# A change to a kernel

A Trainium2 kernel in Tile. Each change is traced through the code before it is run; then its result is given, and at the end why.

## The inputs

From the reference program:

~~~python
D_MODEL = 1024
BATCH = 1
SEQ = 256
DEPTH = 2
CHUNK = 64
Q_BLOCK = 128
N_MEM = 256
EPS = 1e-6
F32 = jnp.float32
GLA_HEADS = 4
GLA_DK = 32
GLA_DV = 64
GLA_GATE_RANK = 16
GLA_GATE_TAU = 16.0
GLA_QK = GLA_HEADS * GLA_DK
GLA_V = GLA_HEADS * GLA_DV
S5_GROUPS = 16
S5_GROUP_CH = 16
S5_STATE = 64
S5_WIDTH = S5_GROUPS * S5_GROUP_CH
S5_DT_MIN = 1e-3
S5_DT_MAX = 1e-1
FOX_HEADS = 8
FOX_DH = 64
FOX_W = FOX_HEADS * FOX_DH
XA_HEADS = 4
XA_DH = D_MODEL // XA_HEADS
D_FF = 2816
N_BRANCH = 3
IN_SIZES = (GLA_QK, GLA_QK, GLA_V, GLA_V, GLA_GATE_RANK, S5_WIDTH, FOX_W, FOX_W, FOX_W, FOX_HEADS, N_BRANCH * D_MODEL)
D_IN = GLA_QK + GLA_QK + GLA_V + GLA_V + GLA_GATE_RANK + S5_WIDTH + 3 * FOX_W + FOX_HEADS + N_BRANCH * D_MODEL
kernel_name = 'hybrid_gla_s5_fox_macaron_sandwich'
~~~

The reference program's inputs, by name, type and shape:

~~~text
x: float32 [1, 256, 1024]
mem: float32 [1, 256, 1024]
ffn1_pre_g: float32 [2, 1024]
ffn1_w_gu: float32 [2, 1024, 5632]
ffn1_w_down: float32 [2, 2816, 1024]
ffn1_post_g: float32 [2, 1024]
mix_pre_g: float32 [2, 1024]
w_in: float32 [2, 1024, 5656]
gla_gate_w: float32 [2, 16, 128]
gla_gate_b: float32 [2, 128]
gla_norm_g: float32 [2, 256]
w_gla_up: float32 [2, 256, 1024]
s5_a_re: float32 [2, 16, 64]
s5_a_im: float32 [2, 16, 64]
s5_log_dt: float32 [2, 16]
s5_b_re: float32 [2, 16, 64, 16]
s5_b_im: float32 [2, 16, 64, 16]
s5_c_re: float32 [2, 16, 16, 64]
s5_c_im: float32 [2, 16, 16, 64]
s5_d: float32 [2, 256]
s5_glu_w: float32 [2, 256, 256]
s5_glu_b: float32 [2, 256]
w_s5_up: float32 [2, 256, 1024]
fox_f_b: float32 [2, 8]
w_fox_up: float32 [2, 512, 1024]
w_mix_out: float32 [2, 1024, 1024]
mix_post_g: float32 [2, 1024]
xa_pre_g: float32 [2, 1024]
xa_mem_g: float32 [2, 1024]
xa_w_q: float32 [2, 1024, 1024]
xa_w_kv: float32 [2, 1024, 2048]
xa_w_o: float32 [2, 1024, 1024]
xa_post_g: float32 [2, 1024]
ffn2_pre_g: float32 [2, 1024]
ffn2_w_gu: float32 [2, 1024, 5632]
ffn2_w_down: float32 [2, 2816, 1024]
ffn2_post_g: float32 [2, 1024]
~~~

## The kernel

This version passes the check below. Parts that the changes do not touch are left out, as marked.

~~~python
import math
from contextlib import ExitStack
import concourse.bass as bass
import concourse.tile as tile
from concourse import mybir
from concourse._compat import with_exitstack
F32 = mybir.dt.float32
F32R = mybir.dt.float32r
BF16 = mybir.dt.bfloat16
I32 = mybir.dt.int32
AF = mybir.ActivationFunctionType
ALU = mybir.AluOpType
AX = mybir.AxisListType
PSUM = bass.MemoryType.PSUM
L, D, SEQ, NMEM, DFF = 2, 1024, 256, 256, 2816
KT = D // 128
NFT = DFF // 128
EPS = 1e-6
NEG = -3.0e38
TWO_PI_A = 6.28125
TWO_PI_B = float.fromhex("0x1.fb4p-10")
TWO_PI_C = 2.0 * math.pi - TWO_PI_A - TWO_PI_B
ROUND = 12582912.0
E_F32 = 2.7182817459106445
E_REL = math.log(math.e / E_F32)
PI_IN = 3.1415925
WB = 7
WF = 5
HALF = 1024
WARM = 6
TAIL = 5
C_ID, C_FM, C_P2, C_HM, C_END = 0, 128, 512, 520, 524
PASSES = ((0, 0), (0, 1), (1, 0))
def full(t):
    return t if isinstance(t, bass.AP) else t[:]
def halves(ap):
    return [ap[:, n * 512:(n + 1) * 512] for n in range(2)]
def two(ap):
    return full(ap).rearrange("p (a b) -> p a b", a=2)
class Trunk:
    def __init__(self, ctx, tc, a):
        self.tc, self.nc, self.a = tc, tc.nc, a
        nc = self.nc
        self.per = ctx.enter_context(tc.tile_pool(name="per", bufs=1))
        self.wp = ctx.enter_context(tc.tile_pool(name="wp", bufs=WB, reuse_waits="tile"))
        self.mm = ctx.enter_context(tc.tile_pool(name="mm", bufs=4, space=PSUM))
        self.pa = ctx.enter_context(tc.tile_pool(name="pa", bufs=1, space=PSUM))
        self.dr = ctx.enter_context(tc.tile_pool(name="dr", bufs=2, space=bass.MemoryType.DRAM))
        self.tasks, self.credit, self.eager = [], 0.0, False
        per = self.per
        self.x = per.tile([128, 2, D], F32, name="x")
        self.cst = per.tile([128, C_END], F32, name="cst")
        self.mhalf = per.tile([128, 8], F32, name="mhalf")
        self.ebase = per.tile([128, 8], F32, name="ebase")
        self.er = per.tile([128, 8, 64], F32, name="er")
        self.ei = per.tile([128, 8, 64], F32, name="ei")
        self.rho = per.tile([128, 8, 64], F32, name="rho")
        self.col = per.tile([128, 40], F32, name="col")
        self.ident = self.cst[:, C_ID:C_ID + 128]
        self.fmask = self.cst[:, C_FM:C_FM + 384]
        self.pow2 = self.cst[:, C_P2:C_P2 + 8]
    def make_plan(self, depth):
        a = self.a
        self.plan, self.parts = [], []
        def add(ap, n=2048):
            for c in range(0, n, HALF):
                self.plan.append(ap[:, c:min(c + HALF, n)])
        def ffn(l, i):
            gu, dn = a[f"ffn{i}_gu"], a[f"ffn{i}_dn"]
            q = 0
            for j in range(NFT):
                add(gu[l, j])
                if j >= 4 and j % 2 == 0:
                    n = min(q + 2, NFT - TAIL)
                    for k in range(q, n):
# ... lines 76 to 89 left out
            def gate(b, c):
                add(a["w_cols"][l, 6 + 4 * b + c])
            def up(b, c):
                if b == 2:
                    add(a["w_fup"][l, c], 1024)
                else:
                    add(a["w_up"][l, b, c], 512)
# ... lines 97 to 119 left out
    def house(self, homes):
        at = self.parts.pop(0)
        for n, home in enumerate(homes):
            self.homes[at - len(homes) + n] = home
    def room(self, lag=0):
        return self.n_split < len(self.plan) and (self.n_split in self.homes or self.n_ring < WB - lag)
    def fetch(self, upto):
        while self.n_dma < min(upto, len(self.plan)):
            src = self.plan[self.n_dma]
            wf = self.wp.tile([128, HALF], F32, tag="wf", name="wf", bufs=WF)
            n = src.shape[1]
            self.nc.sync.dma_start(wf[:, 0:n], src)
            self.raw[self.n_dma] = (wf, n)
            self.n_dma += 1
    def split_next(self, eng=None, defer=False):
# ... lines 135 to 142 left out
        else:
            self.n_ring += 1
            h = self.wp.tile([128, HALF], F32R, tag="wh", name="wh")
            lo = self.wp.tile([128, HALF], F32R, tag="wl", name="wl")
# ... lines 147 to 151 left out
    def ahead(self, lag=1):
        while self.room(lag):
            self.split_next()
    def take(self):
        while self.n_split <= self.n_take:
            self.split_next()
        self.n_take += 1
        return self.ready.pop(self.n_take - 1)
    def free(self, n=1):
        for _ in range(n):
            self.n_ring -= self.n_free not in self.homes
            self.n_free += 1
    def start(self, gen, first=False):
        t = [gen, 0]
        self.tasks.insert(0 if first else len(self.tasks), t)
        return t
    def run_tasks(self, share=1.0):
        self.credit += share
        if self.credit < 1.0:
            return
        self.credit -= 1.0
        for t in list(self.tasks):
            t[1] -= 1
            if t[1] <= 0:
                try:
                    t[1] = next(t[0]) or 1
                except StopIteration:
                    self.tasks.remove(t)
    def finish(self, t):
        if t in self.tasks:
            for _ in t[0]:
                pass
            self.tasks.remove(t)
    def tick(self):
        if not self.eager:
            self.ahead()
        self.rest()
    def rest(self, share=1.0):
        self.run_tasks(share)
        if self.eager:
            self.ahead()
    def split(self, h, lo, src, eng=None, vector=False, defer=False):
        h = full(h)
        if vector:
            self.nc.vector.tensor_copy(h, src)
        else:
            self.nc.scalar.copy(h, src)
        def low():
            (eng or self.nc.vector).tensor_tensor(full(lo), src, h.bitcast(F32), op=ALU.subtract)
        if defer:
            return low
        low()
    def split_ps(self, h, lo, ps):
        h, src = full(h), full(ps)
        if len(h.shape) == 3:
            src = src.rearrange("p (a b) -> p a b", a=h.shape[1])
        self.split(h, lo, src)
    def mm3(self, out, lhs, rhs, start, stop):
        for n, (i, j) in enumerate(PASSES):
            self.nc.tensor.matmul(out, lhsT=lhs[i], rhs=rhs[j], start=start and n == 0, stop=stop and n == 2)
    def gain(self, src):
        g = self.per.tile([128, D], F32, tag="gain", name="gain", bufs=2)
        self.nc.sync.dma_start(g, src.partition_broadcast(128))
        return g
    def gains(self, *names):
        yield 4
        self.gp, *gn = [self.gain(src) for src in names]
        self.gn = gn[0] if gn else None
    def bank(self):
        return self.mm.tile([128, 512], F32, tag="mm", name="mm")
    def pbank(self, i):
        return self.pa.tile([128, 512], F32, tag=f"pa{i}", name="pa")
    def xt(self):
        h = self.per.tile([128, KT, 256], F32R, tag="xth", name="xth")
        lo = self.per.tile([128, KT, 256], F32R, tag="xtl", name="xtl")
        return h, lo
    def proj_cols(self, xt):
        xh, xl = xt
        ps = self.bank()
        for n in range(2):
            h, lo = self.take()
            for k in range(4):
                kk = 4 * n + k
                for i in range(2):
                    w = slice(k * 256 + i * 128, k * 256 + i * 128 + 128)
                    self.mm3(ps[:, i * 256:(i + 1) * 256], (h[:, w], lo[:, w]), (xh[:, kk, :], xl[:, kk, :]),
                             kk == 0 and i == 0, kk == KT - 1 and i == 1)
            self.free()
            if n == 0:
# ... lines 241 to 260 left out
    def head(self, width):
# ... lines 262 to 264 left out
        def go(t, xt, *hooks):
            tk = slice(t * 128, (t + 1) * 128)
            c = 0
            for g in range(2):
                order = ((0, 0), (0, 1), (1, 0), (0, 2), (1, 2), (1, 1)) if g == 0 else (
                    (0, 0), (1, 0), (0, 1), (1, 1), (0, 2), (1, 2))
                for m, (i, n) in enumerate(order):
                    a, b = PASSES[n]
                    for k in range(kc):
                        kk = ((2 * g + i) * kc + k) % KT
                        out = ps[t] if width == 512 else ps[g][:, t * 256:(t + 1) * 256]
                        first = m == 0 and k == 0 and (g == 0 or width == 256)
                        last = m == 5 and k == kc - 1 and (g == 1 or width == 256)
                        for at, hook in hooks:
                            if c == at:
# ... lines 280 to 284 left out
    def acc_banks(self):
        return [[self.pbank(2 * t + n) for n in range(2)] for t in range(2)]
    def rows(self, banks, w, lhs, k, nk, t, ns=(0, 1)):
        tk = slice(t * 128, (t + 1) * 128)
        for n in ns:
            c = slice(n * 512, (n + 1) * 512)
            self.mm3(banks[t][n], (lhs[0][:, tk], lhs[1][:, tk]), (w[0][:, c], w[1][:, c]), k == 0, k == nk - 1)
    def rows_step(self, banks, lhs, k0, nk):
        for i in range(len(lhs)):
            w = self.take()
            for t in range(2):
                self.rows(banks, w, lhs[i], k0 + i, nk, t)
            self.free()
            self.tick()
    def tail(self, banks, lhs, k0, nk):
        n_last = nk - k0
        w = [self.take() for _ in range(n_last)]
        def go(t, *hooks):
            for n in range(2):
                for i in range(n_last):
                    for c, hook in hooks:
                        if c == n_last * n + i:
                            hook()
                    self.rows(banks, w[i], lhs[i], k0 + i, nk, t, (n,))
        return go, n_last
    def work(self):
        return self.per.tile([128, D], F32, tag="nw", name="nw", bufs=2)
    def sumsq(self, src, n, f=1.0):
        s = self.per.tile([128, 1], F32, tag=f"ss{n}", name="ss", bufs=4)
        jk = self.per.tile([128, 512], BF16, tag="junk", name="junk")
        self.nc.scalar.activation(jk, src, AF.Square, scale=math.sqrt(f / D), accum_out=s)
        return s
    def rstd(self, ss, eps):
        v = self.per.tile([128, 1], F32, tag="rv", name="rv", bufs=2)
        r = self.per.tile([128, 1], F32, tag="rr", name="rr", bufs=2)
        self.nc.vector.tensor_scalar(v, ss[0], ss[1], eps, op0=ALU.add, op1=ALU.add)
        self.nc.gpsimd.tensor_tensor(r, v, self.mhalf[:, 0:1], op=ALU.pow)
        return r
# ... lines 323 to 325 left out
        def square(n):
            ss.append(self.sumsq(banks[n], n, f))
        def times(n):
            self.nc.vector.tensor_tensor(halves(yg)[n], banks[n], halves(g)[n], op=ALU.mult)
        def second():
            square(1)
            r = self.rstd(ss, f * EPS)
            times(1)
            return yg, r
        return square, times, second
    def post2(self, t, yg, r):
        for o, xx in zip(halves(yg), halves(self.x[:, t])):
            self.nc.vector.scalar_tensor_tensor(xx, o, r, xx, op0=ALU.mult, op1=ALU.add)
    def pre1(self, src, g):
        i, gg = halves(src), halves(g)
        r = self.rstd([self.sumsq(x, n) for n, x in enumerate(i)], EPS)
        return i, gg, r
    def pre2(self, x, g, r):
        hn = self.work()
        for o, i, gg in zip(halves(hn), x, g):
            self.nc.vector.scalar_tensor_tensor(o, i, r, gg, op0=ALU.mult, op1=ALU.mult)
        return hn
    def turn(self, hn, q):
        ps = self.bank()
        for i in range(4):
            k = q * 4 + i
            self.nc.tensor.transpose(ps[:, i * 128:(i + 1) * 128], hn[:, k * 128:(k + 1) * 128], self.ident)
        return ps
    def pre3(self, t, q, ps, xt, vector=False):
        s = (slice(None), slice(q * 4, q * 4 + 4), slice(t * 128, (t + 1) * 128))
        self.split(xt[0][s], xt[1][s], ps[:].rearrange("p (a b) -> p a b", a=4), vector=vector)
    def turned(self, t, hn, xt):
        for q, ps in enumerate([self.turn(hn, q) for q in range(2)]):
            self.pre3(t, q, ps, xt)
# ... lines 360 to 371 left out
        def turn(t, q):
            self.pre3(t, q, self.turn(st[t], q), xt)
        def early():
            self.post2(0, *y0)
            h0 = self.pre1(self.x[:, 0], gpre)
            st["p1"] = self.post1(banks[1], gpost, half)
            st["p1"][0](0)
            st[0] = self.pre2(*h0)
            st["p1"][1](0)
            turn(0, 0)
# ... lines 382 to 386 left out
        def late():
            self.post2(1, *y1)
            st[1] = self.pre2(*self.pre1(self.x[:, 1], gpre))
# ... lines 390 to 403 left out
    def store(self, banks, tail):
        nc, out = self.nc, self.a["out"]
        for t in range(2):
            tail[0](t)
            square, times, second = self.post1(banks[t], self.gp, True)
            square(0)
            times(0)
            y, r = second()
            for n, (o, xx) in enumerate(zip(halves(y), halves(self.x[:, t]))):
                nc.vector.scalar_tensor_tensor(xx, o, r, xx, op0=ALU.mult, op1=ALU.add)
                nc.sync.dma_start(out[t * 128:(t + 1) * 128, n * 512:(n + 1) * 512], xx)
    def first(self, g, width):
        V = self.nc.vector
# ... lines 417 to 419 left out
        def factor(t):
            x = halves(self.x[:, t])
            ss = [self.sumsq(x[0], 0)]
            if t == 0:
                ss.append(self.per.tile([128, 1], F32, tag="ss1", name="ss", bufs=4))
                jk = halves(hn[1])[1]
                V.scalar_tensor_tensor(jk, x[1], 1.0 / D, x[1], op0=ALU.mult, op1=ALU.mult, accum_out=ss[1])
            else:
                ss.append(self.sumsq(x[1], 1))
            r[t] = self.rstd(ss, EPS)
        def times(t, n):
            V.scalar_tensor_tensor(halves(hn[t])[n], halves(self.x[:, t])[n], r[t], g[n], op0=ALU.mult, op1=ALU.mult)
# ... lines 432 to 445 left out
        def early():
            self.pre3(1, 0, self.turn(hn[1], 0), xt)
            times(1, 1)
# ... lines 449 to 454 left out
    def ffn(self, xt, ps, pool, extra=None):
        nc = self.nc
        hs = [None] * NFT
        def two_halves():
            t = pool.tile([128, 2, HALF], F32R, tag="e0", name="we")
            return t[:, 0], t[:, 1]
        self.house((two_halves, lambda: [pool.tile([128, HALF], F32R, tag=n, name="we") for n in ("e1", "e2")]))
        def split_h(j, src):
            hh = pool.tile([128, 256], F32R, tag="hh", name="hh", bufs=6)
            hl = pool.tile([128, 256], F32R, tag="hl", name="hl", bufs=6)
            self.split(hh, hl, src)
            hs[j] = (hh, hl)
        def act(gate, up, n):
            sil = pool.tile([128, n], F32, tag=f"sil{n}", name="sil", bufs=2)
            nc.scalar.activation(sil, gate, AF.Silu)
            h = pool.tile([128, n], F32, tag=f"h{n}", name="h", bufs=2)
            nc.vector.tensor_tensor(h, sil, up, op=ALU.mult)
            return h
        def first_tiles():
            for j, p in enumerate(ps):
                h = [act(p[:, t * 256:t * 256 + 128], p[:, t * 256 + 128:t * 256 + 256], 128) for t in range(2)]
                yield 2
                pt = self.bank()
                for t in range(2):
                    nc.tensor.transpose(pt[:, t * 128:(t + 1) * 128], h[t], self.ident)
                split_h(j, pt[:, 0:256])
        self.start(first_tiles())
        acc = None
        q = 0
        for j in range(2, NFT):
            p = self.proj_cols(xt)
            split_h(j, act(p[:, 0:256], p[:, 256:512], 256))
            self.run_tasks()
            if extra is not None and j == 3:
                self.start(extra())
            if j >= 4 and j % 2 == 0:
                if acc is None:
                    acc = self.acc_banks()
# ... lines 493 to 496 left out
    def s5_setup(self, l, pool):
        nc, a = self.nc, self.a
        V, G, S, T = nc.vector, nc.gpsimd, nc.scalar, nc.tensor
        col = self.col
        nc.sync.dma_start(col, a["cols"][l])
        ct = pool.tile([128, 2, 8, 32], F32, tag="ct", name="ct")
        nc.sync.dma_start(ct, a["s5_ct"][l])
        bt = pool.tile([128, 2, 8, 32], F32, tag="bt", name="bt")
        nc.sync.dma_start(bt, a["s5_bt"][l])
        n = [0]
        def t8(*shape):
            n[0] += 1
            return pool.tile([128] + list(shape or (8,)), F32, tag=f"s{n[0]}", name=f"s{n[0]}")
        def tt(o, x, y, op, eng=V):
            eng.tensor_tensor(o, x, y, op=op)
            return o
        def exp1(x):
            e, c = t8(), t8()
            G.tensor_tensor(e, self.ebase, x, op=ALU.pow)
            V.tensor_scalar(c, x, E_REL, 1.0, op0=ALU.mult, op1=ALU.add)
            return e, c
# ... lines 518 to 540 left out
        S.activation(sh, r, AF.Sin, scale=0.5)
# ... lines 542 to 585 left out
        def times(x, k, m):
            return x.unsqueeze(2).to_broadcast([128, 8, m, 32]), k.rearrange("p k j -> p j k").unsqueeze(
                3).to_broadcast([128, 8, m, 32])
        wa = pool.tile([128, 2, 8, 4, 32], F32, tag="e0", name="wa")
        w1, w2 = [pool.tile([128, 8, 4, 32], F32, tag=n, name=n) for n in ("e1", "e2")]
        a3, b3 = w1[:, :, 0:3], w2[:, :, 0:3]
        for i in range(2):
            S.copy(wa[:, i, :, 3], bt[:, i])
            tt(a3, *times(bt[:, 0], (ar, ai)[i][:, 1:4], 3), ALU.mult)
            tt(b3, *times(bt[:, 1], (ai, ar)[i][:, 1:4], 3), ALU.mult)
# ... lines 596 to 598 left out
        m2 = self.m2 = self.per.tile([128, 2, 8, 128], F32, tag="m2", name="m2")
        m3 = self.m3 = self.per.tile([128, 2, 8, 4, 32], F32, tag="m3", name="m3")
        m1 = self.m1 = self.per.tile([128, 8, 4, 32], F32, tag="m1", name="m1")
        V.memset(m1, 0.0)
        yield 2
        for i in range(2):
            for q in range(2):
# ... lines 606 to 608 left out
                for j in range(4):
                    T.transpose(ps[:, j * 128:(j + 1) * 128], wa[:, i, 4 * q + j].rearrange("p k h -> p (k h)"), self.ident)
                S.copy(m2[:, i, 4 * q:4 * q + 4], ps[:].rearrange("p (a b) -> p a b", a=4))
                yield
            tt(m3[:, i], (w1, w2)[i], (w2, w1)[i], (ALU.add, ALU.subtract)[i])
            yield
        hk = pool.tile([128, 8, 4, 32], F32, tag="hk", name="hk")[0:32]
# ... lines 616 to 623 left out
        dd = pool.tile([128, 8, 32], F32, tag="dd", name="dd")[0:32]
        tt(dd, self.ident[0:32, 0:32].unsqueeze(1).to_broadcast([32, 8, 32]),
           col[0:32, 32:40].unsqueeze(2).to_broadcast([32, 8, 32]), ALU.mult)
        tt(hk[:, :, 3], hk[:, :, 3], dd, ALU.add)
        for s in range(4):
            S.copy(m1[32 * s:32 * s + 32, :, 0:4 - s], hk[:, :, s:4])
        yield
        er, ei = self.er, self.ei
        V.memset(er[:, :, 0:1], 1.0)
        V.memset(ei[:, :, 0:1], 0.0)
        for k in range(6):
            m = 1 << k
            cb = cs[:, k + 2, :].unsqueeze(2).to_broadcast([128, 8, m])
            sb = sn[:, k + 2, :].unsqueeze(2).to_broadcast([128, 8, m])
            lo, hi = slice(0, m), slice(m, 2 * m)
            y1, y2 = u1[:, :, lo], u2[:, :, lo]
            tt(y1, er[:, :, lo], cb, ALU.mult)
            tt(y2, ei[:, :, lo], sb, ALU.mult)
            tt(er[:, :, hi], y1, y2, ALU.subtract)
            tt(y1, er[:, :, lo], sb, ALU.mult)
            tt(y2, ei[:, :, lo], cb, ALU.mult)
            tt(ei[:, :, hi], y1, y2, ALU.add)
            if k % 2:
                yield
    def gla_gates(self, l, psm, com, pool):
        nc, a, col = self.nc, self.a, self.col
        V, S = nc.vector, nc.scalar
        def tl(shape, name):
            return pool.tile(shape, F32, tag=name, name=name)
        z, gd = self.gz, tl([128, 256], "dg")[0:16]
        S.copy(gd, psm[0:16, 0:256])
        S.activation(z[32:40, 256:512], psm[32:40, 0:256], AF.Identity, bias=col[32:40, 5:6])
        yield
        pz = self.pbank(0)
        nc.tensor.matmul(pz[:, 0:256], lhsT=self.gw, rhs=gd, start=True, stop=True)
        S.activation(z[:, 0:256], pz[:, 0:256], AF.Identity, bias=col[:, 4:5])
        zz = self.per.tile([128, D], F32, tag="gain", name="zz", bufs=2)
        ze, zu, zl = zz[:, 0:512], zz[:, 512:1024], tl([128, 512], "zl")
        self.zeu = ze, zu
        S.activation(ze, z, AF.Abs)
        S.activation(ze, ze, AF.Exp, scale=-1.0)
        V.tensor_scalar(z, z, 0.0, None, op0=ALU.min)
        yield
        V.tensor_scalar(zu, ze, 1.0, None, op0=ALU.add)
        S.activation(zl, zu, AF.Ln)
        V.scalar_tensor_tensor(zu, zu, -1.0, ze, op0=ALU.add, op1=ALU.subtract)
        yield
        V.tensor_tensor(z, z, zl, op=ALU.subtract)
        V.tensor_tensor(z, z, zu, op=ALU.add)
        g = tl([128, 256], "g")
        V.tensor_tensor_scan(g, self.scan0, z[:, 0:256], 0.0, op0=ALU.mult, op1=ALU.add)
        yield
        self.fc = com.tile([128, 256], F32, tag="fc", name="fc")
        V.tensor_tensor_scan(self.fc[32:40], self.scan0[32:40, 1:2].to_broadcast([8, 256]), z[32:40, 256:512], 0.0,
                             op0=ALU.mult, op1=ALU.add)
        eg, ieg, dg = tl([128, 256], "eg"), tl([128, 256], "ieg"), tl([128, 256], "dg")
        S.activation(eg, g, AF.Exp, scale=1.0 / 16.0)
        S.activation(ieg, g, AF.Exp, scale=-1.0 / 16.0)
        g3 = g[:].rearrange("p (c i) -> p c i", c=4)
        V.tensor_tensor(dg[:].rearrange("p (c i) -> p c i", c=4), g3[:, :, 63:64].to_broadcast([128, 4, 64]), g3,
                        op=ALU.subtract)
        S.activation(dg, dg, AF.Exp, scale=1.0 / 16.0)
        self.ge = (eg, ieg, dg)
    def gla(self, l, psm, vg, sgg, com, pool):
        yield from self.gla_gates(l, psm, com, pool)
        yield
        qs, ks = self.qk
        nc, ident = self.nc, self.ident
        V, S, G, T = nc.vector, nc.scalar, nc.gpsimd, nc.tensor
        eg, ieg, kd = self.ge
        def tl(shape, name):
            return pool.tile(shape, F32, tag=name, name=name)
        hm = self.cst[:, C_HM:C_HM + 4]
        kie, keg, ae = tl([128, 256], "g"), self.zeu[0][:, 0:256], tl([128, 3], "ae")
        V.tensor_tensor(kd, ks, kd, op=ALU.mult)
        V.tensor_tensor(kie, ks, ieg, op=ALU.mult)
        V.tensor_tensor(keg, ks, eg, op=ALU.mult)
        S.copy(ae, eg[:, 63:255:64])
        yield 2
        pkt = self.pbank(1)
        for t in range(2):
            T.transpose(pkt[:, t * 128:(t + 1) * 128], kd[:, t * 128:(t + 1) * 128], ident)
        kdt = tl([128, 512], "zl")[:, 0:256].rearrange("p (a b) -> p a b", a=2)
        S.copy(kdt, two(pkt[:, 0:256]))
        yield
        qb = []
        for e in (eg, ieg):
            V.tensor_tensor(e, qs, e, op=ALU.mult)
            qb.append(self.per.tile([128, 4, 256], F32, tag="nw", name="qb", bufs=2))
            V.tensor_tensor(qb[-1], e[:].unsqueeze(1).to_broadcast([128, 4, 256]),
                            hm.unsqueeze(2).to_broadcast([128, 4, 256]), op=ALU.mult)
            yield
        qf = eg
        asel = two(self.zeu[1])
        for pr in range(2):
            at = self.pbank(pr)
            for c in (2 * pr, 2 * pr + 1):
                o = slice(64 * (c % 2), 64 * (c % 2) + 64)
                cc = slice(c * 64, c * 64 + 64)
                for i, k in ((0, kie), (1, keg)):
                    T.matmul(at[o, i * 256:(i + 1) * 256], lhsT=k[:, cc], rhs=qb[i][:, :, cc], start=True, stop=True)
            S.copy(asel[:, pr], at[:, 256:512])
            V.copy_predicated(asel[:, pr], self.gmask, at[:, 0:256])
            yield
        st = [self.zeu[0][:, 0:256], self.zeu[0][:, 256:512], tl([128, 256], "g")]
        pds = self.pbank(0), self.pbank(1)
        for c in range(3):
            r = slice(64 * (c % 2), 64 * (c % 2) + 64)
            T.matmul(pds[c % 2][:, (c // 2) * 256:(c // 2) * 256 + 256], lhsT=kdt[r, c // 2], rhs=vg[r, c // 2],
                     start=True, stop=True)
        hm = hm.unsqueeze(2).to_broadcast([128, 4, 64])
        for c in range(3):
            s4 = st[c].rearrange("p (h e) -> p h e", h=4)
            V.tensor_tensor(s4, pds[c % 2][:, (c // 2) * 256:(c // 2) * 256 + 256].rearrange("p (h e) -> p h e", h=4), hm,
                            op=ALU.mult)
            if c:
                V.scalar_tensor_tensor(st[c], st[c - 1], ae[:, c:c + 1], st[c], op0=ALU.mult, op1=ALU.add)
        po = self.pbank(3)
        ggain = tl([128, 256], "scan0")
        nc.sync.dma_start(ggain, self.a["gla_norm_g"][l].partition_broadcast(128))
        yield
        for c in range(4):
            r = slice(64 * (c % 2), 64 * (c % 2) + 64)
            o = po[r, (c // 2) * 256:(c // 2) * 256 + 256]
            if c:
                T.matmul(o, lhsT=qf[:, c * 64:c * 64 + 64], rhs=st[c - 1], start=True, stop=False)
            for h in range(4):
                e = slice(h * 64, h * 64 + 64)
                T.matmul(o[:, e], lhsT=asel[r, c // 2, e], rhs=vg[r, c // 2, e], start=c == 0,
                         stop=c == 0 or h == 3)
            if c == 1:
                yield
        osq, on = tl([128, 512], "zl"), self.zeu[0]
        o8 = osq[:].rearrange("p (a b) -> p a b", a=8)
        S.activation(osq, po, AF.Square)
        ov, orr = tl([128, 8], "ov"), tl([128, 8], "orr")
        V.tensor_tensor(sgg, sgg, ggain[:].unsqueeze(1).to_broadcast([128, 2, 256]), op=ALU.mult)
        V.tensor_reduce(ov, o8, axis=AX.X, op=ALU.add)
        V.tensor_scalar(ov, ov, 1.0 / 64.0, EPS, op0=ALU.mult, op1=ALU.add)
        G.tensor_tensor(orr, ov, self.mhalf, op=ALU.pow)
        yield
        V.tensor_tensor(o8, po[:].rearrange("p (a b) -> p a b", a=8), orr[:].unsqueeze(2).to_broadcast([128, 8, 64]),
                        op=ALU.mult)
        V.scalar_tensor_tensor(on, osq, 0.5, sgg[:].rearrange("p a b -> p (a b)"), op0=ALU.mult, op1=ALU.mult)
        yield 2
        pot = self.pbank(3)
        for t in range(2):
            for k in range(2):
                T.transpose(pot[:, k * 256 + t * 128:k * 256 + t * 128 + 128],
                            on[:, t * 256 + k * 128:t * 256 + k * 128 + 128], ident)
        goh = com.tile([128, 2, 256], F32R, tag="goh", name="goh")
        gol = com.tile([128, 2, 256], F32R, tag="gol", name="gol")
        self.split_ps(goh, gol, pot)
        self.gla_out = (goh, gol, 2)
    def s5(self, l, com):
        nc, u4 = self.nc, self.u4
        V, S, T = nc.vector, nc.scalar, nc.tensor
        m1, m2, m3 = self.m1, self.m2, self.m3
        er, ei, rho = (x[:].rearrange("p j c -> p (j c)") for x in (self.er, self.ei, self.rho))
        def tt(o, x, y, op):
            V.tensor_tensor(o, x, y, op=op)
        yield 6
        vr, vi = self.bank(), self.bank()
        for i, v in enumerate((vr, vi)):
            for j in range(8):
                T.matmul(v[:, j * 64:(j + 1) * 64], lhsT=m2[:, i, j], rhs=u4[:, j], start=j == 0, stop=j == 7)
        z = self.per.tile([128, 2, 512], F32, tag="gain", name="z5", bufs=2)
        w = com.tile([128, 512], F32, tag="w5", name="w5")
        tt(z[:, 0], vr, er, ALU.mult)
        tt(w, vi, ei, ALU.mult)
        tt(z[:, 0], z[:, 0], w, ALU.add)
        yield
        tt(z[:, 1], vi, er, ALU.mult)
        tt(w, vr, ei, ALU.mult)
        tt(z[:, 1], z[:, 1], w, ALU.subtract)
        py = self.pbank(2)
        for j in range(8):
            T.matmul(py[:, j * 64:(j + 1) * 64], lhsT=m1[:, j].rearrange("p k h -> p (k h)"), rhs=u4[:, j],
                     start=j == 0, stop=False)
        yield
        for i in range(2):
            V.tensor_tensor_scan(z[:, i], rho, z[:, i], 0.0, op0=ALU.mult, op1=ALU.add)
        xs = self.per.tile([128, 2, 8, 64], F32, tag="m2", name="xs")
        V.memset(xs[:, :, :, 0:1], 0.0)
        z4 = [z[:, i].rearrange("p (j c) -> p j c", j=8)[:, :, 0:63] for i in range(2)]
        e4 = [e[:, :, 0:63] for e in (self.er, self.ei)]
        x4 = [xs[:, i, :, 1:64] for i in range(2)]
        w4 = w[:].rearrange("p (j c) -> p j c", j=8)[:, :, 0:63]
        yield
        tt(x4[0], z4[0], e4[0], ALU.mult)
        tt(w4, z4[1], e4[1], ALU.mult)
        tt(x4[0], x4[0], w4, ALU.subtract)
        yield
        tt(x4[1], z4[0], e4[1], ALU.mult)
        tt(w4, z4[1], e4[0], ALU.mult)
        tt(x4[1], x4[1], w4, ALU.add)
        yield 2
        for j in range(8):
            for i in range(2):
                T.matmul(py[:, j * 64:(j + 1) * 64], lhsT=m3[:, i, j].rearrange("p k h -> p (k h)"), rhs=xs[:, i, j],
                         start=False, stop=j == 7 and i == 1)
        yu, y2 = z[:, 0], z[:, 1]
        S.activation(y2, py, AF.Square)
        yield
        V.tensor_scalar(y2, y2, 0.044715, 1.0, op0=ALU.mult, op1=ALU.add)
        tt(y2, y2, py, ALU.mult)
        S.activation(w, y2, AF.Tanh, scale=math.sqrt(2.0 / math.pi))
        yield
        V.scalar_tensor_tensor(yu, w, 1.0, py, op0=ALU.add, op1=ALU.mult)
        yv = com.tile([128, 4, 2, 64], F32, tag="suh", name="yv")
        yd = self.dr.tile([128, 512], F32, tag="yd", name="yd")
        nc.sync.dma_start(yd, yu)
        yd = yd[:].rearrange("(e g) (r n) -> e r g n", e=4, r=4)
        for t in range(4):
            nc.sync.dma_start(yv[:, t].rearrange("p q c -> p (q c)"), yd[3 - t])
        yv = yv[:].rearrange("p t q c -> p q t c")
        yield 5
        pg = self.pbank(2)
        for c in range(2):
            for k in range(2):
                T.matmul(pg[:, c * 256:(c + 1) * 256], lhsT=self.glw[:, k, c * 128:(c + 1) * 128],
                         rhs=yv[:, k], start=(k == 0), stop=(k == 1))
        for c in range(2):
            S.activation(y2[:, c * 256:(c + 1) * 256], pg[:, c * 256:(c + 1) * 256], AF.Tanh, scale=0.25,
                         bias=self.hb[:, c:c + 1])
        yield
        for k in range(2):
            V.scalar_tensor_tensor(w[:, k * 256:(k + 1) * 256].rearrange("p (t c) -> p t c", t=4),
                                   y2[:, k * 256:(k + 1) * 256].rearrange("p (t c) -> p t c", t=4), 1.0, yv[:, k],
                                   op0=ALU.add, op1=ALU.mult)
        soh = com.tile([128, 2, 256], F32R, tag="sul", name="soh")
        sol = com.tile([128, 2, 256], F32R, tag="suh", name="sol")
        src = w[:].rearrange("p (q t c) -> p q t c", q=2, t=4)
        oh, ol = (x[:].rearrange("p q (c t) -> p q t c", t=4) for x in (soh, sol))
        for k in range(2):
            S.activation(oh[:, k], src[:, k], AF.Copy, scale=0.25)
            V.scalar_tensor_tensor(ol[:, k], src[:, k], 0.25, oh[:, k].bitcast(F32), op0=ALU.mult, op1=ALU.subtract)
        self.s5_out = (soh, sol, 2)
    def fox_tiles(self, q, pool):
        nc, a = self.nc, self.a
        fq = pool.tile([128, 4, 256], F32, tag="fq", name="fq")
        fk = pool.tile([128, 4, 256], F32, tag="fk", name="fk")
        nc.sync.dma_start(fq[64:128], a["onehot"][0:64, 4 * q:4 * q + 4])
        nc.sync.dma_start(fk[64:128], a["onehot"][64:128, 4 * q:4 * q + 4])
        return fq, fk
    def fox_proj(self, fqk, xt):
        S, V = self.nc.scalar, self.nc.vector
        fcb = self.fc[32:40].unsqueeze(1).to_broadcast([8, 4, 256])
        for dst, sc in zip(fqk, (-0.125, 1.0)):
            ps = two(self.proj_cols(xt))
            for hh in range(2):
                S.activation(dst[0:64, hh:hh + 3:2], ps[64 * hh:64 * hh + 64], AF.Copy, scale=sc)
            if sc == 1.0:
                V.tensor_copy(dst[64:72], fcb)
            else:
                V.tensor_scalar(dst[96:104], fcb, -1.0, None, op0=ALU.mult)
            self.rest()
    def fox(self, q, fqk, fv, out, pool):
        nc = self.nc
        V, S, T = nc.vector, nc.scalar, nc.tensor
        fq, fk = fqk
        spans = ((0, slice(0, 128)), (1, slice(128, 384)))
        lms, pts = {}, {}
        def tl(shape, name):
            return pool.tile(shape, F32, tag=name, name=name, bufs=2)
        def logits(i):
            lg = self.pbank(0)
            T.matmul(lg[:, 0:128], lhsT=fq[:, i, 0:128], rhs=fk[:, i, 0:128], start=True, stop=True)
            T.matmul(lg[:, 128:384], lhsT=fq[:, i, 128:256], rhs=fk[:, i], start=True, stop=True)
            lm, nm, sm = tl([128, 512], "lm")[:, 0:384], tl([128, 2], "nm"), tl([128, 2], "sm")
            for b, c in spans:
                V.tensor_tensor_reduce(lm[:, c], self.fmask[:, c], lg[:, c], scale=1.0, scalar=3e38, op0=ALU.add, op1=ALU.min, accum_out=nm[:, b:b + 1])
                S.activation(lm[:, c], lm[:, c], AF.Exp, scale=-1.0, bias=nm[:, b:b + 1], accum_out=sm[:, b:b + 1])
            lms[i] = (lm, sm)
        def scale(i):
            lm, sm = lms[i]
            V.reciprocal(sm, sm)
            for b, c in spans:
                V.tensor_scalar(lm[:, c], lm[:, c], sm[:, b:b + 1], None, op0=ALU.mult)
        def turn(i):
            lm, _ = lms.pop(i)
            pt = self.pbank(1)
            for n in range(3):
                T.transpose(pt[:, n * 128:(n + 1) * 128], lm[:, n * 128:(n + 1) * 128], self.ident)
            pts[i] = tl([128, 512], "ptn")[:, 0:384]
            S.copy(pts[i], pt[:, 0:384])
        pf = [None]
        def value(i):
            if i % 2 == 0:
                pf[0] = self.bank()
            o = pf[0][64 * (i % 2):64 * (i % 2) + 64]
            c = slice((4 * q + i) * 64, (4 * q + i) * 64 + 64)
            p = pts.pop(i)
            T.matmul(o[:, 0:256], lhsT=fv[:, 0, c], rhs=p[:, 0:256], start=True, stop=False)
            T.matmul(o[:, 128:256], lhsT=fv[:, 1, c], rhs=p[:, 256:384], start=False, stop=True)
            if i % 2:
                hp = (4 * q + i) // 2
                self.split_ps(out[0][:, hp], out[1][:, hp], pf[0][:, 0:256])
        for s in range(7):
            if s >= 3:
                value(s - 3)
            if 2 <= s < 6:
                turn(s - 2)
            if s < 4:
                logits(s)
                self.n_logits = s + 1
            yield
            if s < 4:
                scale(s)
    def s5_load(self, l, psu, com):
        nc, a = self.nc, self.a
        su = com.tile([128, 4, 2, 64], F32, tag="suh", name="su")
        for q in range(2):
            nc.scalar.copy(su[:, :, q], psu[:, q * 256:(q + 1) * 256].rearrange("p (c s) -> p s c", s=4))
        self.u4 = com.tile([128, 8, 64], F32, tag="sul", name="u4")
        ud = self.dr.tile([128, 512], F32, tag="ud", name="ud")
        nc.sync.dma_start(ud, su[:].rearrange("p s q c -> p (s q c)"))
        ud = ud[:].rearrange("(r g) (s n) -> s g r n", r=4, s=4)
        for s in range(4):
            nc.sync.dma_start(self.u4[32 * s:32 * s + 32].rearrange("g (r q) c -> g r (q c)", r=4), ud[s])
        self.glw = com.tile([128, 2, 256], F32, tag="glw", name="glw")
        nc.sync.dma_start(self.glw, a["s5_glu"][l])
        self.hb = com.tile([128, 2], F32, tag="hb", name="hb")
        nc.vector.tensor_scalar(self.hb, self.col[:, 2:4], 0.5, None, op0=ALU.mult)
    def mixer(self, l, xt, pvr, com):
        tc, nc = self.tc, self.nc
        V, S, G = nc.vector, nc.scalar, nc.gpsimd
        fox = tuple(com.tile([128, 4, 256], F32R, tag=n, name=n) for n in ("foh", "fol"))
        fx = self.fox_tiles(0, com)
        with tc.tile_pool(name=f"gla_{l}", bufs=1, reuse_waits="tile") as gp:
            self.scan0 = gp.tile([128, 256], F32, tag="scan0", name="scan0")
            nc.sync.dma_start(self.scan0, self.a["scan0"].partition_broadcast(128))
            self.gmask = gp.tile([128, 256], I32, tag="gmask", name="gmask")
            nc.sync.dma_start(self.gmask, self.a["gmask"])
            self.gz = gp.tile([128, 512], F32, tag="z", name="z")
            V.memset(self.gz[:, 256:512], 0.0)
            vg = gp.tile([128, 2, 256], F32, tag="vg", name="vg")
            sgg = gp.tile([128, 2, 256], F32, tag="sgg", name="sgg")
            xh, xl = xt
            wh, wl = self.take()
            psm = self.bank()
            for k in range(KT):
                w = slice(k * 64, (k + 1) * 64)
                self.mm3(psm[0:64, 0:256], (wh[:, w], wl[:, w]), (xh[:, k, :], xl[:, k, :]), k == 0, k == KT - 1)
            self.free()
            gla = self.start(self.gla(l, psm, vg, sgg, com, gp))
            self.run_tasks()
            self.ahead()
            for t in range(2):
                S.copy(vg[:, t], pvr[t][:, 0:256])
                sg = gp.tile([128, 256], F32, tag="g", name="sg")
                S.activation(sg, pvr[t][:, 256:512], AF.Tanh, scale=0.5)
                V.scalar_tensor_tensor(sgg[:, t], sg, 1.0, pvr[t][:, 256:512], op0=ALU.add, op1=ALU.mult)
            self.eager = True
            pqk = self.proj_cols(xt)
            qs = gp.tile([128, 256], F32, tag="qs", name="qs")
            ks = gp.tile([128, 256], F32, tag="ks", name="ks")
            S.activation(qs, pqk[:, 0:256], AF.Copy, scale=32.0 ** -0.5)
            S.copy(ks, pqk[:, 256:512])
            self.qk = qs, ks
            self.rest()
            psu = self.proj_cols(xt)
            self.s5_load(l, psu, com)
            s5 = self.start(self.s5(l, com))
            self.rest()
            self.fox_proj(fx, xt)
            fv = com.tile([128, 2, 512], F32, tag="fv", name="fv")
            pv = self.proj_rows(xt)
            for t in range(2):
                S.copy(fv[:, t], pv[t])
            self.rest()
            f0 = self.start(self.fox(0, fx, fv, fox, com), True)
            gts = [self.gates(xt, com) for _ in range(2)]
            self.finish(gla)
        late = tc.tile_pool(name=f"late_{l}", bufs=1, reuse_waits="tile")
        lp = late.__enter__()
        acc = lp.tile([128, 4, 512], F32, tag="acc", name="acc")
        while self.n_logits < 4:
            self.run_tasks()
        fx = self.fox_tiles(1, com)
        self.fox_proj(fx, xt)
        self.finish(f0)
        f1 = self.start(self.fox(1, fx, fv, fox, com), True)
        self.merge2(0, 0, gts, self.gla_out, acc)
        self.merge2(0, 2, [self.gates(xt, com) for _ in range(2)], self.gla_out, acc)
        for c in (0, 2):
            gts = [self.gates(xt, com) for _ in range(2)]
# ... lines 1011 to 1017 left out
        self.gp, self.gn = self.gain(self.a["mix_post_g"][l]), self.gain(self.a["xa_pre_g"][l])
        self.eager = False
        return late, lp, acc, gts
    def gates(self, xt, pool):
        ps = self.proj_cols(xt)
        gt = pool.tile([128, 512], F32, tag="gt", name="gt", bufs=2)
        self.nc.scalar.activation(gt, ps, AF.Tanh, scale=0.5)
        self.rest()
        return gt
# ... lines 1027 to 1039 left out
    def merge2(self, b, c0, gts, branch, acc):
        V = self.nc.vector
        for c, gt in zip((c0, c0 + 1), gts):
            pu = self.up(branch)
            if b == 0:
                V.scalar_tensor_tensor(acc[:, c], gt, 1.0, pu, op0=ALU.add, op1=ALU.mult)
            else:
                V.scalar_tensor_tensor(gt, gt, 1.0, pu, op0=ALU.add, op1=ALU.mult)
                self.nc.gpsimd.tensor_tensor(acc[:, c], acc[:, c], gt, op=ALU.add)
            self.run_tasks(branch[2] / 4)
    def merge_last(self, gts, branch, acc):
        V, S = self.nc.vector, self.nc.scalar
        mt = self.xt()
        prev = None
        for c in range(5):
            if c < 4:
                gt = gts[c]
                pu = self.up(branch, False)
                if c in (0, 1):
                    self.split_next(self.nc.gpsimd)
# ... lines 1060 to 1068 left out
    def xa_mem(self, l, com):
        ms = [com.tile([128, D], F32, tag=n, name="mem") for n in ("fq", "fk")]
        for t in range(2):
            self.nc.sync.dma_start(ms[t], self.a["mem"][t * 128:(t + 1) * 128])
        gm = com.tile([128, D], F32, tag="fv", name="gm")
        self.nc.sync.dma_start(gm, self.a["xa_mem_g"][l].partition_broadcast(128))
        yield 6
        self.mem = ms
# ... lines 1077 to 1082 left out
    def xa_mem_t(self, mt):
        for t in range(2):
            self.turned(t, self.mem[t], mt)
            yield
    def xa_softmax(self, h, qt, kt, pts, com, pool):
        V, S, T = self.nc.vector, self.nc.scalar, self.nc.tensor
        yield
        lg = self.pbank(h % 2)
        for t in range(2):
            for k in range(2):
# ... lines 1093 to 1095 left out
        nm = pool.tile([128, 2], F32, tag="nm", name="nm", bufs=2)
        sm = pool.tile([128, 2], F32, tag="sm", name="sm", bufs=2)
        V.tensor_reduce(nm, two(lg), axis=AX.X, op=ALU.max, negate=True)
        p = com.tile([128, 512], F32, tag="gt", name="p", bufs=2)
# ... lines 1100 to 1107 left out
        yield
        pp = self.pbank(2 + h % 2)
        for m in range(2):
            for t in range(2):
                T.transpose(pp[:, m * 256 + t * 128:m * 256 + t * 128 + 128],
                            p[:, t * 256 + m * 128:t * 256 + m * 128 + 128], self.ident)
        tags = (("lm", 2), ("ptn", 2)) if h < 2 else ((("suh", 1), ("sul", 1)), (("m1", 1), ("glw", 1)))[h - 2]
        pts[h] = [(self.per if n == "m1" else com).tile([128, 2, 256], F32R, tag=n, name="pt", bufs=b) for n, b in tags]
        self.split_ps(*pts[h], pp)
    def xa_value(self, h, v, pt, ot):
        po = self.bank()
        for i in range(2):
            e = slice(h * 256 + i * 128, h * 256 + i * 128 + 128)
            for m in range(2):
                self.mm3(po[:, i * 256:(i + 1) * 256], [x[m][h // 2][:, e.start % 512:e.start % 512 + 128] for x in v],
                         [x[:, m] for x in pt], m == 0, m == 1)
        self.split_ps(ot[0][:, 2 * h:2 * h + 2], ot[1][:, 2 * h:2 * h + 2], po)
    def xa(self, xt, mt, kt, com, lp, pool):
        S, V = self.nc.scalar, self.nc.vector
# ... lines 1127 to 1130 left out
        self.house([lambda ns=ns: [com.tile([128, HALF], F32R, tag=n, name="we") for n in ns]
                    for ns in (("foh", "fol"), ("fq", "fk"))])
        for h in range(4):
            qt = [com.tile([128, 2, 256], F32R, tag=n, name="qT") for n in ("goh", "gol")]
# ... lines 1135 to 1139 left out
        vh = lp.tile([128, 2, D], F32R, tag="acc", name="v")
        vl = com.tile([128, 2, 512], F32R, tag="fv", name="v")
        vl = [[vl[:, t], lp.tile([128, 512], F32R, tag="gt", name="v", bufs=2)] for t in range(2)]
# ... lines 1143 to 1162 left out
    def xa_values(self, hs, v, pts, ot):
        for h in hs:
            self.xa_value(h, v, pts[h], ot)
            yield
    def xa_key(self, q, mt, kt):
        c = slice(2 * (q % 2), 2 * (q % 2) + 2)
        self.split_ps(*[k[q // 2][:, c] for k in kt], self.proj_cols(mt))
    def run(self, depth=L):
# ... lines 1171 to 1178 left out
        row = self.per.tile([128, D], F32, tag="gain", name="gain", bufs=2)[0:1]
        nc.sync.dma_start(row, a["ffn1_pre_g"][0:1])
        gn = [self.pbank(2), self.pbank(3)]
        for i in range(WARM):
            nc.tensor.matmul(warm, lhsT=zero[:, 0:128], rhs=zero, start=i == 0, stop=i == WARM - 1)
# ... lines 1184 to 1186 left out
        for xx, src in zip(halves(self.x[:, 0]), halves(a["x"][:, 0])):
            nc.sync.dma_start(xx, src)
        nc.sync.dma_start(self.ident, a["cst"][:, C_ID:C_ID + 128])
        self.fetch(2)
        nc.sync.dma_start(self.x[:, 1], a["x"][:, 1])
        nc.vector.memset(self.mhalf, -0.5)
        nc.vector.memset(self.ebase, E_F32)
        self.fetch(WF)
        nc.sync.dma_start(self.cst[:, C_ID + 128:], a["cst"][:, C_ID + 128:])
        xt, ps = self.first(gn, 256)
        for l in range(depth):
            self.start(self.gains(a["ffn1_post_g"][l], a["mix_pre_g"][l]))
            self.gw = self.per.tile([16, 128], F32, tag="gw", name="gw")
            nc.sync.dma_start(self.gw, a["gla_gate_w"][l])
            with tc.tile_pool(name=f"f1_{l}", bufs=1, reuse_waits="tile") as pool:
                acc, tail = self.ffn(xt, ps, pool, lambda: self.s5_setup(l, pool))
                xt, ps = self.boundary(acc, tail, True, width=512)
            with tc.tile_pool(name=f"mx_{l}", bufs=1, reuse_waits="tile") as com:
                late, lp, acc, gts = self.mixer(l, xt, ps, com)
                with tc.tile_pool(name=f"xa_{l}", bufs=1, reuse_waits="tile") as pool:
                    mt = tuple(self.per.tile([128, KT, 256], F32R, tag=n, name="mt") for n in ("m2", "m3"))
# ... lines 1208 to 1211 left out
                    def mix_home():
                        t = lp.tile([128, 2, HALF], F32R, tag="acc", name="we")
                        return t[:, 0], t[:, 1]
                    self.house((mix_home, lambda: [p.tile([128, HALF], F32R, tag=n, name="we")
                                                   for p, n in ((self.per, "m1"), (com, "fv"))]))
                    for k in range(0, KT - TAIL, 2):
                        self.rows_step(banks, pairs[k:min(k + 2, KT - TAIL)], k, KT)
                    self.finish(mem)
                    tail = self.tail(banks, pairs[KT - TAIL:], KT - TAIL, KT)
                    kt = [[com.tile([128, 4, 256], F32R, tag=n, name="kT") for n in ns] for ns in (("foh", "fol"), ("fq", "fk"))]
                    xt, _ = self.boundary(banks, tail, False, fill=lambda q: self.xa_key(q, mt, kt))
                    self.start(self.gains(a["xa_post_g"][l], a["ffn2_pre_g"][l]))
                    banks, tail = self.xa(xt, mt, kt, com, lp, pool)
                    xt, ps = self.boundary(banks, tail, False, width=256)
                late.__exit__(None, None, None)
            end = l + 1 == depth
            self.start(self.gains(a["ffn2_post_g"][l], *([] if end else [a["ffn1_pre_g"][l + 1]])))
            with tc.tile_pool(name=f"f2_{l}", bufs=1, reuse_waits="tile") as pool:
# ... lines 1230 to 1235 left out
def trunk_kernel(ctx: ExitStack, tc: tile.TileContext, aps):
    trunk = Trunk(ctx, tc, aps)
    with tc.manual_schedule():
        trunk.run()
def _layout(inp):
# ... lines 1241 to 1243 left out
    def cols(w):
        n = w.shape[2] // 128
        k = w.shape[1] // 128
        return w.reshape(L, k, 128, n, 128).transpose(0, 3, 2, 1, 4)
    def chunks(w):
        n = w.shape[2] // 256
        return np.ascontiguousarray(w.reshape(L, KT, 128, n, 256).transpose(0, 3, 2, 1, 4)).reshape(L, n, 128, 2048)
    def rows(w):
        return np.ascontiguousarray(
            w.reshape(L, -1, 2, 128, w.shape[2]).transpose(0, 1, 3, 2, 4)).reshape(L, -1, 128, 2 * w.shape[2])
    def rows4(w):
        return np.ascontiguousarray(
            w.reshape(L, -1, 4, 128, w.shape[2]).transpose(0, 1, 3, 2, 4)).reshape(L, -1, 128, 4 * w.shape[2])
# ... lines 1257 to 1265 left out
    p, at = {}, 0
# ... lines 1267 to 1320 left out
    o["gmask"] = np.ascontiguousarray(
        np.tile((np.arange(64)[None, :] >= (r % 64)[:, None]).astype(np.int32), (1, 4)))
# ... lines 1323 to 1328 left out
def kernel(**inputs):
# ... lines 1330 to 1333 left out
    from concourse.bass_utils import run_bass_kernel_spmd as _run
    nc = _bacc.Bacc("TRN2", target_bir_lowering=False, num_devices=1)
    arrays, aps = {}, {}
    for name, a in _layout(inputs).items():
        arrays[f"in_{name}"] = a
        aps[name] = nc.dram_tensor(f"in_{name}", a.shape, _mybir.dt.from_np(a.dtype), kind="ExternalInput").ap()
    aps["out"] = nc.dram_tensor("out_x", (SEQ, D), F32, kind="ExternalOutput").ap()
# ... lines 1341 to 1345 left out
~~~

## The check

Each version is built for the chip and then run in the instruction-level simulator with its race detector on. The run must end, and the outputs must be finite and agree with the reference within bounds. A version can fail by a data race, a semaphore race, a deadlock, NaN or inf, wrong values, a read of memory that it has not written, or a refusal by the build. The simulator fills memory that was never written with NaN and refuses most reads of bytes that still belong to an earlier tile. Tile gives a tile its slot at its first write; tiles of one tag take their slots in the order in which the code first writes them, while other ready work may be reordered; a deadlock over slots is found when the kernel is built.

## Change 1, to the kernel above

~~~diff
--- before.py
+++ after.py
@@ -797,9 +797,10 @@
         tt(w, vr, ei, ALU.mult)
         tt(z[:, 1], z[:, 1], w, ALU.subtract)
         py = self.pbank(2)
+        def out(j):
+            return py[64 * (j % 2):64 * (j % 2) + 64, (j // 2) * 128:(j // 2) * 128 + 128]
         for j in range(8):
-            T.matmul(py[:, j * 64:(j + 1) * 64], lhsT=m1[:, j].rearrange("p k h -> p (k h)"), rhs=u4[:, j],
-                     start=j == 0, stop=False)
+            T.matmul(out(j), lhsT=u4[:, j], rhs=m1[:, j].rearrange("p k h -> p (k h)"), start=j < 2, stop=False)
         yield
         for i in range(2):
             V.tensor_tensor_scan(z[:, i], rho, z[:, i], 0.0, op0=ALU.mult, op1=ALU.add)
@@ -818,10 +819,10 @@
         tt(w4, z4[1], e4[0], ALU.mult)
         tt(x4[1], x4[1], w4, ALU.add)
         yield 2
-        for j in range(8):
-            for i in range(2):
-                T.matmul(py[:, j * 64:(j + 1) * 64], lhsT=m3[:, i, j].rearrange("p k h -> p (k h)"), rhs=xs[:, i, j],
-                         start=False, stop=j == 7 and i == 1)
+        for i in range(2):
+            for j in range(8):
+                T.matmul(out(j), lhsT=xs[:, i, j], rhs=m3[:, i, j].rearrange("p k h -> p (k h)"), start=False,
+                         stop=j > 5 and i == 1)
         yu, y2 = z[:, 0], z[:, 1]
         S.activation(y2, py, AF.Square)
         yield
@@ -829,15 +830,16 @@
         tt(y2, y2, py, ALU.mult)
         S.activation(w, y2, AF.Tanh, scale=math.sqrt(2.0 / math.pi))
         yield
-        V.scalar_tensor_tensor(yu, w, 1.0, py, op0=ALU.add, op1=ALU.mult)
+        V.scalar_tensor_tensor(yu.rearrange("p (k j h) -> p j k h", k=4, j=4), w[:].rearrange("p (j k h) -> p j k h", k=4, j=4),
+                               1.0, py[:].rearrange("p (j k h) -> p j k h", k=4, j=4), op0=ALU.add, op1=ALU.mult)
+        yield 2
+        pt = self.pbank(2)
+        for k in range(4):
+            T.transpose(pt[:, (3 - k) * 128:(4 - k) * 128], yu[:, k * 128:(k + 1) * 128], self.ident)
         yv = com.tile([128, 4, 2, 64], F32, tag="suh", name="yv")
-        yd = self.dr.tile([128, 512], F32, tag="yd", name="yd")
-        nc.sync.dma_start(yd, yu)
-        yd = yd[:].rearrange("(e g) (r n) -> e r g n", e=4, r=4)
-        for t in range(4):
-            nc.sync.dma_start(yv[:, t].rearrange("p q c -> p (q c)"), yd[3 - t])
+        S.copy(yv[:].rearrange("p t q c -> p (t q c)"), pt)
         yv = yv[:].rearrange("p t q c -> p q t c")
-        yield 5
+        yield 2
         pg = self.pbank(2)
         for c in range(2):
             for k in range(2):
~~~

### Trace

1. The diff in order.
- Hunk 1 adds `out(j)`, a 64-partition by 128-column block of `py` (tag `pa2`). It swaps the operands of the eight `m1` products and sets `start=j < 2`.
- Hunk 2 makes `i` the outer loop of the `m3` products, swaps their operands, and sets `stop=j > 5 and i == 1`.
- Hunk 3 changes the write of `yu` to a permuted pattern. It adds a second `pa2` tile `pt` with four transposes and one `S.copy` into `yv` (tag `suh`). It removes the DRAM tile `yd` with its five DMAs, and changes `yield 5` into `yield 2` before and after the transposes.

2. Shapes of the first products.
- `lhsT=u4[:, j]` is [128, 64] and `rhs=m1[:, j]` flattened is [128, 128], so the output is [64, 128].
- `out(0)` is partitions 0-63, columns 0-127. `out(1)` is partitions 64-127, the same columns. `out(4)` is 0-63, columns 256-383. `out(7)` is 64-127, columns 384-511.
- The bank holds 512 fp32 columns, so all fit. An output at partition 64 is also formed by `at[o, ...]` in `gla`, and it meets the 0/32/64/96 start positions. The shapes close.

3. Does a later start clear an earlier partial sum? By the Trainium skill's PSUM page, a first matmul clears the bits of the whole bank, only in the quadrants it writes.
- j=0 clears quadrants 0 and 1; j=1 clears quadrants 2 and 3. Neither touches the other's bits.
- j=2 finds columns 128-255 clear in quadrants 0 and 1 and overwrites. j=7 does the same in quadrants 2 and 3.
- In hunk 2 every `start` is False, so `i=0` and `i=1` both add. The last products of the two halves, j=6 and j=7, carry `stop`.
- Each element gets one `m1` and two `m3` contributions, as before. This closes.

4. Who wrote the operands? `u4` is filled by DMAs in `s5_load`, and its slot `sul` is next claimed by `soh`, after these reads. `xs[:, i, j]` is [128, 64], with column 0 from the memset and columns 1 to 63 from `x4`. `m3[:, i, j]` flattened is [128, 128]. All bytes are written before use.

5. The layout of the result. Write j = 2r + q. The old value at partition (k h), column (j c) now sits at partition 64q + c, column 128r + 32k + h. Square, the polynomial, the product with `py` and Tanh are elementwise over equal layouts, so `w` and `py` agree. No value moves between them.

6. The permuted write. `yu.rearrange("p (k j h) -> p j k h", k=4, j=4)` has h=32, so element (r, k, h) goes to column 128k + 32r + h.
- First: r=0, k=0 goes to 0. Middle: r=2, k=1 reads 288 and writes 192. Last: r=3, k=3, h=31 goes to 511.
- The map is one-to-one over 512 columns, and the `py`/`w` side reads columns 0 to 511 in plain order. The values are right if the instruction can be formed.

7. Can it be formed? The destination's free pattern is [32, 4], [128, 4], [1, 32] as step and count.
- Merging j with k needs an outer step of 128 × 4 = 512, but it is 32. Merging k with h needs an outer step of 32, but it is 128. Three free dimensions remain.
- `w` and `py` merge to one run of 512 in memory, though the call writes them as three dimensions.
- The other printed `scalar_tensor_tensor` calls need at most two free dimensions. The gate product reads `yv[:, k]` as [128, 4], [1, 64] and is split with `for k in range(2)`. `ol[:, k]` is [1, 4], [4, 64] and is split likewise, although a single call over q would need three.

8. Do three dimensions fit this instruction? The Trainium skill's overview gives 64-byte instructions, and its DVE page on scalar operands says the layout with three 3-D patterns, `s3s3d3_tt`, has no immediate.
- This operation has three tensors, two operators and the immediate 1.0. That layout is therefore not available to it, and at least one pattern must be shorter.
- The three-free-dimension uses in `times(...)` are `tensor_tensor`, which has the larger layout, so they do not license this one.
- An asymmetric layout with a 3-D destination is not excluded by that text. The likely reading, matched by the k loops in step 7, is two free dimensions per operand, and then the build refuses the call.

9. The transposes. `pt[i, (3-k)*128 + p] = yu[p, k*128 + i]`, with i = 32r + h and p = 64q + c.
- For k=0 the columns are 384-511, which is t=3. For k=3 they are 0-127, which is t=0.
- The old path was `yv[(r g), t, q, c]` from `yd[3 - t]`, so k = 3 - t with g = h. The two agree.
- `self.ident` is [128, 128] fp32, and each output is 128 columns in one bank.

10. Slots. `pt` takes `pa2` after the last reader of `py`, which is the `yu` operation. `pg` takes it after `S.copy` has read `pt`. No printed code in the mixer claims `pa2` between them: `gla` uses 0, 1 and 3, and `fox` uses 0 and 1. The wait chain is V, T, S, T, with no link back to later code, so no deadlock arises here.

11. `yv` in `suh`. Its first write moves from a DMA to `S.copy`, after `su` has been read out to `ud`. `sol` claims `suh` only after the gate product has read `yv`. `z` stays live in its `gain` slot through `pg`. Removing `yd` takes its five DMAs and their waits together, and no reader remains. The shorter yields change interleaving; the waits that the data needs still come from tile accesses.

12. Other engine rules. The `yu` operation has one PSUM input, which the vector engine allows. The copy from `pt` runs on the scalar engine with an fp32 output in SBUF. `py` is only read, and the new DVE read order across the bank is linear.

13. Weighing. Arithmetic, accumulation bits, slots and ordering close. The open risk is the three-dimensional destination of a `scalar_tensor_tensor` with an immediate, where a 64-byte instruction lacks room for three 3-D patterns and the nearby code splits its calls. If this is refused it is met first, at the build. The forecast is a build refusal, with a sizable chance that the layout admits the pattern and everything passes.

Verdict before the run: the build refuses it (chance of passing: 42 in 100).

### Result

The version was refused by the build.

~~~text
AssertionError: scalar_tensor_tensor: out lowers to [[1024, 128], [32, 4], [128, 4], [1, 32]], which has 3 free dimensions of more than one element; the compiler back end takes at most two besides the partition dimension (contiguous dimensions merge: slice or rearrange the operand so that they do, or issue one scalar_tensor_tensor per outer index) (the compiler back end: "ScalarTensorTensor instruction requires 2D or 3D inputs")
  line 882, in fox_proj: self.rest()
  line 190, in rest: self.run_tasks(share)
  line 177, in run_tasks: t[1] = next(t[0]) or 1
  line 833, in s5: V.scalar_tensor_tensor(yu.rearrange("p (k j h) -> p j k h", k=4, j=4), w[:].rearrange("p (j k h) -> p j k h", k=4, j=4),
~~~

## Trying a fix

Steps 7 and 8 found this. The message's out pattern [32, 4], [128, 4], [1, 32] on line 833 is the permuted `yu` destination, three free dimensions where two are allowed. One call per k leaves [128, 4], [1, 32] for `w` and `py`.

~~~diff
--- before.py
+++ after.py
@@ -831,6 +831,9 @@
         S.activation(w, y2, AF.Tanh, scale=math.sqrt(2.0 / math.pi))
         yield
-        V.scalar_tensor_tensor(yu.rearrange("p (k j h) -> p j k h", k=4, j=4), w[:].rearrange("p (j k h) -> p j k h", k=4, j=4),
-                               1.0, py[:].rearrange("p (j k h) -> p j k h", k=4, j=4), op0=ALU.add, op1=ALU.mult)
+        yk = yu.rearrange("p (k j h) -> p k j h", k=4, j=4)
+        wk = w[:].rearrange("p (j k h) -> p k j h", k=4, j=4)
+        pk = py[:].rearrange("p (j k h) -> p k j h", k=4, j=4)
+        for k in range(4):
+            V.scalar_tensor_tensor(yk[:, k], wk[:, k], 1.0, pk[:, k], op0=ALU.add, op1=ALU.mult)
         yield 2
         pt = self.pbank(2)
~~~

Each call writes 128 contiguous columns of `yu` and reads four runs of 32 from `w` and `py`. Four calls cover all 512 columns once, with the same map, and no tile is added. What remains is a fault that the refusal hid: the half-bank accumulation, or the order of `pa2` users around left-out lines such as `proj_rows`. Both look sound, so a pass is likely. Chance of passing: 87 in 100.

The patched version passed the check.

The pass bears out that the destination with three free dimensions was the only obstacle that the check found; the patched version was not run on a chip. The patch cures the fault for the check and keeps the swapped products and the transposes. It gives up the single call over 512 columns for four over 128. The matmul outputs could carry the permutation instead. The run tested the start flags, slots and shorter yields together, so none is proven alone.

## Why change 1 failed

The deciding rule comes from the build's refusal: the compiler back end takes at most two free dimensions besides the partition dimension for this instruction, after contiguous ones merge. Before the change `yu`, `w` and `py` were passed in one plain order, each a single run of 512 columns, and the rearrangement into `yv` was left to the DMAs through `yd`.

On a chip. The build refuses this version, so no program exists and nothing reaches a chip.

The trace in hindsight. The verdict was right. Step 7 decided it: it recounted the destination and showed that nothing merges. Step 8 rested partly on a guess: it inferred the two-dimension limit from an instruction layout without an immediate and from nearby split calls, and left an asymmetric layout open. The result settles that doubt for `out`. The start flags, transposes and slot order that steps 3, 9 and 10 closed are consistent with the patched version, which keeps `start=j < 2`, the four transposes and the `pa2` order.

To carry over. When a change permutes an operand of `scalar_tensor_tensor`, write out its free dimensions as step and count, drop those of one element, merge those whose outer step equals inner step times inner count, and check that at most two remain. A permuted `tensor_tensor` operand elsewhere does not show that this instruction takes three.
